# A change to a kernel

A Trainium2 kernel in raw Bass. Each change is traced through the code before it is run; then its result is given, and at the end why.

## The inputs

From the reference program:

~~~python
D_MODEL = 1024
BATCH = 1
SEQ = 128
DEPTH = 1
DEC_BATCH = 1
DEC_SEQ = 512
PAST_LEN = 256
GRID_W = 64
RET_HEADS = 4
RET_KD = D_MODEL // 8
RET_VD = D_MODEL // 4
RET_CHUNK = 128
DIFF_HEADS = 8
DIFF_HD = D_MODEL // 16
Q_BLOCK = 128
ROPE_BASE = 10000.0
N_GROUPS = 4
EXPERTS_PER_GROUP = 8
N_EXPERTS = N_GROUPS * EXPERTS_PER_GROUP
EXPERT_TOP_K = 2
EXPERT_FF = D_MODEL // 4
NORM_EPS = 1e-6
RET_QK_W = RET_HEADS * RET_KD
RET_V_W = RET_HEADS * RET_VD
DIFF_QK_W = DIFF_HEADS * 2 * DIFF_HD
DIFF_V_W = DIFF_HEADS * 2 * DIFF_HD
IN_WIDTHS = (RET_QK_W, RET_QK_W, RET_V_W, RET_V_W, DIFF_QK_W, DIFF_QK_W, DIFF_V_W, D_MODEL, D_MODEL)
IN_SPLITS = tuple(sum(IN_WIDTHS[:i + 1]) for i in range(len(IN_WIDTHS) - 1))
IN_W = sum(IN_WIDTHS)
kernel_name = 'hybrid_retention_diffattn_hmoe_diffusion_step'
F32 = jnp.float32
~~~

The reference program's inputs, by name, type and shape:

~~~text
x_prompt: float32 [1, 128, 1024]
x_sample: float32 [1, 512, 1024]
cache_diff_k: float32 [1, 1, 256, 8, 2, 64]
cache_diff_v: float32 [1, 1, 256, 8, 128]
state_ret_fwd: float32 [1, 1, 4, 128, 256]
state_ret_bwd: float32 [1, 1, 4, 128, 256]
c: float32 [1, 1024]
c_ctx: float32 [1024]
w_ada: float32 [1, 1024, 6144]
b_ada: float32 [1, 6144]
norm1_g: float32 [1, 1024]
norm2_g: float32 [1, 1024]
w_in: float32 [1, 1024, 8192]
ret_decay_fwd: float32 [1, 4]
ret_decay_bwd: float32 [1, 4]
ret_norm_g: float32 [1, 1024]
diff_lambda_q1: float32 [1, 64]
diff_lambda_k1: float32 [1, 64]
diff_lambda_q2: float32 [1, 64]
diff_lambda_k2: float32 [1, 64]
diff_subln_g: float32 [1, 128]
w_ret_o: float32 [1, 1024, 1024]
w_diff_o: float32 [1, 1024, 1024]
w_o: float32 [1, 1024, 1024]
router_group_w: float32 [1, 1024, 4]
router_group_b: float32 [1, 4]
router_expert_w: float32 [1, 1024, 32]
router_expert_b: float32 [1, 32]
moe_w_gate: float32 [1, 32, 1024, 256]
moe_w_up: float32 [1, 32, 1024, 256]
moe_w_down: float32 [1, 32, 256, 1024]
final_norm_g: float32 [1024]
~~~

## The kernel

This version passes the check below. Parts that the changes do not touch are left out, as marked.

~~~python
from contextlib import ExitStack
import numpy as np
import concourse.bass as bass
from concourse import mybir
F32 = mybir.dt.float32
F32R = mybir.dt.float32r
I32 = mybir.dt.int32
U32 = mybir.dt.uint32
ALU = mybir.AluOpType
ACT = mybir.ActivationFunctionType
AXX = mybir.AxisListType.X
P = 128
D = 1024
KC = D // P
NT = 5
PT = NT - 1
N512 = 512
N256 = 256
# ... lines 19 to 22 left out
GRP, EPG, NE, FF = 4, 8, 32, 256
# ... lines 24 to 30 left out
def host_constants():
# ... lines 32 to 51 left out
    at, off = 0, {}
    for k, v in parts.items():
        off[k] = (at, at + v.shape[1])
# ... lines 55 to 58 left out
    r["ramp128"] = np.broadcast_to(i, (P, P))
    r["ramp32"] = np.broadcast_to(np.arange(32), (P, 32))
# ... lines 61 to 68 stand in the diff
    at, roff = 0, {}
    for k, v in r.items():
# ... lines 71 to 73 left out
def build(nc, a, o, coff, roff, nconst, nroute):
    ctx = ExitStack()
    with ctx:
        sem_names = {}
        def sem(name):
            s = ctx.enter_context(nc.semaphore(name))
            sem_names[name] = s
            return s
        def sb(name, shape, dt=F32):
            return ctx.enter_context(nc.sbuf_tensor(name, shape, dt))
        KB = 256
        arena_base = -(-nc.sbuf_base // 32) * 32
        arena = sb("arena", [P, 198 * KB])
        def at(kb, n, kb_end=None):
            v = arena[:, int(kb * KB):int(kb * KB) + n]
            return v
        def split_at(name, kb, k, n, dt=F32R):
            return nc.alloc_sbuf_tensor_at(name, [P, k, n], dt, offset=arena_base + kb * 1024)
        def tiles(kb, t, n):
            return at(kb, t * n).rearrange("p (t n) -> p t n", t=t)
# ... lines 94 to 98 left out
        dq, dk, dv = tiles(0, NT, N512), tiles(10, NT, N512), tiles(20, NT, N512)
        rq, rk = tiles(30, NT, N512), tiles(40, NT, N512)
# ... lines 101 to 114 stand in the diff
        states_b = tiles(178, 4, D)
        ret = tiles(178, NT, D)
# ... lines 117 to 130 left out
        rows_t = at(62.5, P)
# ... lines 132 to 159 stand in the diff
            v = at(scr_at[0], n)
            scr_at[0] += -(-n // 8) / 32
            return v
# ... lines 163 to 167 left out
        e_max, e_idx = scratch(2 * NT).rearrange("p (k t) -> p k t", k=2), scratch(2 * NT).rearrange("p (k t) -> p k t", k=2)
        e_x, e_den = scratch(NT), scratch(NT)
# ... lines 170 to 183 stand in the diff
        assert scr_at[0] <= 198, scr_at[0]
# ... lines 185 to 189 left out
        ssq, msq, rstd = sb("ssq", [P, NT]), sb("msq", [P, NT]), sb("rstd", [P, NT])
        neg_half = sb("neg_half", [P, 48])
        cols = sb("cols", [P, 25])
# ... lines 193 to 201 left out
        var_e, ret_rstd = sb("var_e", [P, RH]), sb("ret_rstd", [P, RH])
# ... lines 203 to 209 stand in the diff
        score = [psf[:, 2 * N512:2 * N512 + KEYS], psf[:, 2 * N512 + KEYS:2 * N512 + 2 * KEYS]]
        h2_dram = nc.dram_tensor("h2_rows", [NT * P, D], F32).ap()
        gates_dram = nc.dram_tensor("gates", [2, P, NT, D], F32).ap()
        y_dram = nc.dram_tensor("y_rows", [SLOTS, D], F32).ap()
        mod_dram = nc.dram_tensor("mod_rows_dram", [2, 6 * D], F32).ap()
# ... lines 215 to 240 stand in the diff
        def unit(s, hh):
            out = []
# ... lines 243 to 268 stand in the diff
                1: [("U", 1, 0, 7), ("U", 1, 1, 4), ("RT", PT)],
# ... lines 270 to 281 left out
        for item in [x for s in ("dq0", "dk0", "dv0") for x in section(s)]:
# ... lines 283 to 288 left out
        for s, hh, half in (("rg0", 0, None), ("rg0", 1, None), ("rg1", 0, 0), ("rg1", 1, 1)):
# ... lines 290 to 298 left out
        def attention(half, work):
            for i in range(3):
                prep(4 * half, i)
            mine = [s for s in range(len(steps)) if steps[s][0] // 4 == half]
            extra = {4 * half + h: [(4 * half + h + 1, i) for i in range(3)] for h in range(3)}
            share = [work[len(work) * j // len(mine):len(work) * (j + 1) // len(mine)] for j in range(len(mine))]
            for j, s in enumerate(mine):
                h, t = steps[s]
                plan.append(("S", s))
                if j:
                    plan.append(("AT", s - 1))
                for item in share[j]:
                    emit(item)
                if t in (1, 2, 3) and h in extra:
                    prep(*extra[h][t - 1])
                if j:
                    plan.append(("PV", s - 1))
            plan.append(("AT", mine[-1]))
            plan.append(("PV", mine[-1]))
        attention(0, [x for s in ("gr0", "gr1", "gd0", "gd1") for x in section(s)])
# ... lines 319 to 342 stand in the diff
        plan.append(("R", NT - 1))
        plan.append(("L", NT - 1))
        where = {(item[:3] if item[0] == "mm" else item): n for n, item in enumerate(dense)}
        def final_engine(n):
            kind, what = dense[n][0], dense[n][1]
# ... lines 348 to 357 left out
        for item in dense:
            if item[0] == "mm" and item[1][:2] in ("dq", "dk") and item[2] < PT and item[3] == 1:
                rope_at[item[1:3]] = len(rope_at) + 1
        gate_at = {}
# ... lines 362 to 372 stand in the diff
        u_before = 0
# ... lines 374 to 386 left out
        ld_w = [sem("ld_w0"), sem("ld_w1")]
# ... lines 388 to 393 left out
        pe_dense, freed_a, freed_d = sem("pe_dense"), sem("freed_a"), sem("freed_d")
        rope_done, gate_done, merged = sem("rope_done"), sem("gate_done"), sem("merged")
        pe_u, u_read, u_keys = sem("pe_u"), sem("u_read"), sem("u_keys")
        pe_rt, rt_read, q_scaled = sem("pe_rt"), sem("rt_read"), sem("q_scaled")
        pe_sc, sc_masked, pe_o, o_read = sem("pe_sc"), sem("sc_masked"), sem("pe_o"), sem("o_read")
# ... lines 399 to 406 stand in the diff
        st_fill = sem("st_fill")
        st_h2 = [sem("st_h2_0"), sem("st_h2_1")]
        ld_x1, ld_g1, ld_route, ld_row2 = sem("ld_x1"), sem("ld_g1"), sem("ld_route"), sem("ld_row2")
        st_sq2, pool2, h2_ready, pe_h2, h2_read, pe_logits = (sem(x) for x in
# ... lines 411 to 429 left out
        def wait_freed(eng, n):
            e, v = freed[n]
            eng.wait_ge(freed_a if e == "A" else freed_d, v)
        def free(ins, n):
            ins.then_inc(freed_a if freed[n][0] == "A" else freed_d, 1)
        @block.sync
        def _(sp):
# ... lines 437 to 455 left out
                sp.dma_start(ada_ring[i % 2], a["w_ada"][0][k * P:(k + 1) * P, 2048 * r:2048 * r + 2048]).then_inc(ld_ada[i % 2], 16)
# ... lines 457 to 464 stand in the diff
                src = a["x_prompt"][0] if t == PT else a["x_sample"][0][t * P:(t + 1) * P, :]
# ... lines 466 to 472 left out
            def mod_out():
                for r in (1, 2):
                    sp.wait_ge(ada_rows, r + 1)
                    for j in range(4):
                        c0 = (4 * r + j) * N512
# ... lines 478 to 485 left out
            def fill_out():
# ... lines 487 to 493 stand in the diff
                             state_out[:, i, :].rearrange("p (h e) -> p h e", h=RH)).then_inc(st_ret, 16)
            def keys_out(half):
                c0 = N512 * half
                wait_freed(sp, where[("mm", f"dk{half}", PT)])
                sp.dma_start(o["out_k"][0, 0].rearrange("t h c d -> t (h c d)")[:, c0:c0 + N512], dk[:, PT, :]).then_inc(st_kv[half], 16)
            def values_out(half):
                c0 = N512 * half
                wait_freed(sp, where[("mm", f"dv{half}", PT)])
                sp.dma_start(o["out_v"][0, 0].rearrange("t h d -> t (h d)")[:, c0:c0 + N512], dv[:, PT, :]).then_inc(st_kv[half], 16)
            def gate_out(n):
                _, s, t, hh = dense[n]
                v = spill_at[dense[n][1:]]
# ... lines 506 to 515 stand in the diff
                sp.dma_start(ctx_v, a["cache_diff_v"][0, 0].rearrange("(t p) h d -> p t (h d)", p=P)[:, :, c0:c0 + N512]).then_inc(ld_ctx[half], 16)
            def residual():
                sp.wait_ge(pe_pv, 40)
                sp.wait_ge(st_ret, 16 * 2)
                sp.wait_ge(st_kv[0], 16 * 2)
                sp.wait_ge(st_kv[1], 16 * 2)
                for t in range(NT):
                    src = a["x_prompt"][0] if t == PT else a["x_sample"][0][t * P:(t + 1) * P, :]
                    sp.dma_start(x1[:, t, :], src).then_inc(ld_x1, 16)
                for s in range(2):
                    sp.dma_start(g1_rows[:, s, :], mod_dram[s, 2 * D:3 * D].partition_broadcast(P)).then_inc(ld_g1, 16)
            def load_gate_up(e, slot):
                for g, w in enumerate((a["moe_w_gate"], a["moe_w_up"])):
                    sp.dma_start(w_gu[slot][:, :, g, :], w[0, e].rearrange("(k p) f -> p k f", p=P)).then_inc(ld_gu[slot], 16)
            def load_down(e, slot):
                sp.dma_start(w_dn[slot], a["moe_w_down"][0, e].rearrange("(k p) n -> p k n", p=P)).then_inc(ld_dn[slot], 16)
            def load_expert(e, slot):
                load_gate_up(e, slot)
                load_down(e, slot)
            for e in plan:
# ... lines 536 to 547 left out
                    fill_out()
# ... lines 549 to 555 stand in the diff
                elif e[0] == "att_end":
# ... lines 557 to 559 left out
                elif e[0] == "dense":
# ... lines 561 to 564 left out
                    if n in unit_end:
# ... lines 566 to 568 left out
                        if item[1][:2] == "dk" and item[3] == 1:
# ... lines 570 to 585 stand in the diff
                        sp.dma_start(rw[:, :, 0:GRP], a["router_group_w"][0].rearrange("(k p) n -> p k n", p=P)).then_inc(ld_route, 16)
                        sp.dma_start(rw[:, :, GRP:36], a["router_expert_w"][0].rearrange("(k p) n -> p k n", p=P)).then_inc(ld_route, 16)
                        sp.dma_start(rb[:, 0:GRP], a["router_group_b"][0].partition_broadcast(P)).then_inc(ld_route, 16)
                        sp.dma_start(rb[:, GRP:36], a["router_expert_b"][0].partition_broadcast(P)).then_inc(ld_route, 16)
                        sp.dma_start(n2_row, a["norm2_g"][0].partition_broadcast(P)).then_inc(ld_route, 16)
                    elif item == ("T4", "m", PT, 1):
                        sp.wait_ge(pe_dense, n + 1)
                        for i in range(2):
# ... lines 594 to 609 stand in the diff
                    for i in range(2):
                        load_gate_up(into[0] + i, into[1] + i)
# ... lines 612 to 661 left out
        def _(pe):
# ... lines 663 to 687 left out
            def dense_item(n):
# ... lines 689 to 692 left out
# ... lines 693 to 717 stand in the diff
                        h, i = t, half
                        c0 = P * (h % 4)
# ... lines 720 to 730 left out
                    else:
# ... lines 732 to 737 left out
                        elif what == "od":
# ... lines 739 to 745 stand in the diff
                        mm = pe.transpose(out[:, k * P:(k + 1) * P], src[k], ident)
                mm.then_inc(pe_dense, 1)
            def update(e):
                _, u, half, b = e
# ... lines 750 to 761 left out
            def router_transposes(t):
                pe.wait_ge(h2_ready, t + 1)
                if t:
                    pe.wait_ge(h2_read, t)
# ... lines 766 to 772 stand in the diff
# ... lines 773 to 962 left out
        def _(act):
            chain = [0]
            def link(ins):
                chain[0] += 1
                ins.then_inc(act_chain, 1)
                act.wait_ge(act_chain, chain[0])
# ... lines 969 to 989 left out
            def scale_copy(dst, src, s, b=None):
                if b is None:
                    return act.activation(dst, src, ACT.Copy, scale=s)
                return act.activation(dst, src, ACT.Identity, scale=s, bias=b)
            def dense_item(n):
                item = dense[n]
                src = B(n % 2)
                if item[0] == "T4":
# ... lines 998 to 1014 left out
                    else:
                        s = 1 if t == PT else 0
                        if what == "h":
# ... lines 1018 to 1037 stand in the diff
                kind = s[:2]
                if kind in ("wr", "wd", "wo"):
                    return
                act.wait_ge(pe_dense, n + 1)
# ... lines 1042 to 1062 left out
                if s == "dq0" and t == 0:
                    act.wait_ge(dve_set, 6)
# ... lines 1065 to 1086 stand in the diff
                    for i in range(2):
                        ins = act.copy(h2T[:, 4 * i:4 * i + 4, t * P:(t + 1) * P], B(5 + i).rearrange("p (k n) -> p k n", k=4))
# ... lines 1089 to 1202 left out
        def _(dve):
            chain = [0]
            def link(ins):
                chain[0] += 1
                ins.then_inc(dve_chain, 1)
                dve.wait_ge(dve_chain, chain[0])
# ... lines 1209 to 1258 left out
            def dense_item(n):
                item = dense[n]
                src = B(n % 2)
                if item[0] == "T4":
                    if freed[n][0] != "D":
                        return
                    _, what, t, half = item
                    dve.wait_ge(pe_dense, n + 1)
                    s = 1 if t == PT else 0
                    if what in ("h", "o"):
# ... lines 1269 to 1285 stand in the diff
                _, s, t, hh = item
                kind = s[:2]
                c0 = N512 * int(s[2]) if len(s) > 2 else 0
                if kind in ("dq", "dk") and t < PT and hh == 1:
# ... lines 1290 to 1297 left out
                    for i in range(4):
                        ins = dve.tensor_tensor(tmp[i], x[:, :, :, i // 2, :], cs[i % 2], ALU.mult)
                    link(ins)
                    dve.tensor_tensor(x[:, :, :, 0, :], tmp[0], tmp[3], ALU.subtract)
                    ins = dve.tensor_tensor(x[:, :, :, 1, :], tmp[1], tmp[2], ALU.add)
                    ins.then_inc(rope_done, 1)
                elif kind == "rg":
# ... lines 1305 to 1312 left out
                    dve.tensor_tensor(ret[:, t, c0:c0 + N256], ret[:, t, c0:c0 + N256], gate_p[:, u % 2, :],
# ... lines 1314 to 1334 stand in the diff
                    m = merge_t[:, n % 2, :]
# ... lines 1336 to 1349 stand in the diff
                    dve.wait_ge(ld_row2, 16 * 4)
                    for i in range(2):
                        ins = dve.scalar_tensor_tensor(out=scale2[:, i, :], in0=scale2[:, i, :], scalar=1.0, in1=n2_row,
# ... lines 1353 to 1355 left out
                dve.wait_ge(pool2, t + 1)
# ... lines 1357 to 1371 stand in the diff
                    i = e[1]
                    dve.wait_ge(w_rounded, i + 1)
                    dve.tensor_tensor(w_lo[i % 2][:], w_raw[i % 2], w_hi[i % 2][:].bitcast(F32), ALU.subtract).then_inc(w_split, 1)
# ... lines 1375 to 1377 left out
                elif e[0] == "U":
                    _, u, half, b = e
# ... lines 1380 to 1389 left out
                    else:
                        for i in range(2):
# ... lines 1392 to 1395 left out
                            ins = dve.scalar_tensor_tensor(out=new[:, h * RV:(h + 1) * RV], in0=old[:, h * RV:(h + 1) * RV],
# ... lines 1397 to 1456 left out
            def ramp_row(ap, lead=NE):
                return ap.unsqueeze(1).to_broadcast([P, lead, ap.shape[1]])
# ... lines 1459 to 1463 left out
            dve.wait_ge(pe_logits, NT)
# ... lines 1465 to 1470 stand in the diff
                n = ramp_n
# ... lines 1472 to 1498 left out
            for t in range(1, NT):
                dve.tensor_tensor(rank_m[:, t, :], rank_m[:, t, :], cnt, ALU.add)
                link(dve.tensor_tensor(cnt_next, cnt, B(4)[:, t * NE:(t + 1) * NE], ALU.add))
# ... lines 1502 to 1510 stand in the diff
                link(ins)
# ... lines 1512 to 1530 left out
            for k in range(2):
                ins = dve.tensor_tensor(val_pair[:, k * NT:(k + 1) * NT, :], val_pair[:, k * NT:(k + 1) * NT, :],
# ... lines 1533 to 1541 left out
            def silu_up(src, par, wait, done):
                ins = dve.scalar_tensor_tensor(out=act_s[:, par, :], in0=act_t[:, par, :], scalar=1.0, in1=src[:, 0:FF],
# ... lines 1544 to 1599 left out
            def link(ins):
                chain[0] += 1
                ins.then_inc(pool_chain, 1)
                pool.wait_ge(pool_chain, chain[0])
# ... lines 1604 to 1693 left out
    main, coff, route, roff = host_constants()
# ... lines 1695 to 1701 left out
~~~

## The check

Each version is built for the chip and then run in the instruction-level simulator with its race detector on. The run must end, and the outputs must be finite and agree with the reference within bounds. A version can fail by a data race, a semaphore race, a deadlock, NaN or inf, wrong values, a read of memory that it has not written, or a refusal by the build. The simulator fills memory that was never written with NaN and refuses most reads of bytes that still belong to an earlier tile.

## Change 1, to the kernel above

~~~diff
--- before.py
+++ after.py
@@ -61,8 +61,6 @@
     r["ramp26"] = np.broadcast_to(np.arange(NPAIR), (P, NPAIR))
     r["x64"] = np.broadcast_to(64 * np.arange(1, 10), (P, 9))
     r["x128"] = np.broadcast_to(128 * np.arange(1, NPAIR), (P, NPAIR - 1))
-    e = np.arange(32)
-    r["lower"] = np.broadcast_to((e[None, :] < e[:, None]).reshape(1, -1), (P, 1024))
     r["ramp20"] = np.broadcast_to(np.arange(OVER), (P, OVER))
     r["token"] = np.arange(NT)[None, :] * P + i[:, None]
     route = np.concatenate([np.asarray(v, np.float32) for v in r.values()], 1)
@@ -101,14 +99,14 @@
         ctx_k, ctx_v = tiles(30, 2, N512), tiles(34, 2, N512)
         gate_t, gate_p = tiles(38, 4, N256), tiles(42, 2, N256)
         rope_t = tiles(82, 4, 256)
-        w_ring = [at(86 + 16 * i, KC * N512).rearrange("p (k n) -> p k n", k=KC) for i in range(2)]
         w_raw = [split_at(f"w_loaded{i}", 86 + 16 * i, KC, N256, F32)[:] for i in range(2)]
         w_lo = [split_at(f"w_low{i}", 86 + 16 * i, KC, N256) for i in range(2)]
         w_hi = [split_at(f"w_high{i}", 94 + 16 * i, KC, N256) for i in range(2)]
-        hT = at(118, KC * NT * P).rearrange("p (k t) -> p k t", k=KC)
-        h_full = split_at("h_whole", 158, KC, NT * P, F32)
-        h_hi, h_lo = split_at("h_high", 118, KC, NT * P), split_at("h_low", 158, KC, NT * P)
-        rv, oT, gd_t = tiles(138, NT, D), at(138, KC * NT * P).rearrange("p (k t) -> p k t", k=KC), tiles(138, NT, D)
+        left = {}
+        for kind, whole_kb, high_kb in (("h", 158, 118), ("o", 138, 118), ("od", 118, 178), ("m", 178, 138)):
+            left[kind] = (split_at(kind + "_whole", whole_kb, NT, D, F32), split_at(kind + "_high", high_kb, NT, D),
+                          split_at(kind + "_low", whole_kb, NT, D))
+        rv, gd_t = tiles(138, NT, D), tiles(138, NT, D)
         xn = tiles(0, NT, D)
         merge = tiles(158, NT, D)
         od = tiles(178, NT, D)
@@ -132,28 +130,26 @@
         ccol = at(63, KC * 32).rearrange("p (k m) -> p k m", k=KC)
         lam_in = at(64, 4 * DH).rearrange("p (v n) -> p v n", v=4)
         decay_e = at(65, 8 * P).rearrange("p (h n) -> p h n", h=8)
-        odT = hT
-        gr_t = tiles(118, NT, D)
         x1 = tiles(0, NT, D)
         g1_rows = tiles(20, 2, D)
-        mT = at(178, KC * NT * P).rearrange("p (k t) -> p k t", k=KC)
-        merge_t = tiles(76, 2, N512)
-        h2T = at(142, KC * NT * P).rearrange("p (k t) -> p k t", k=KC)
+        merge_t = tiles(76, 2, N256)
+        h2T = at(118, KC * NT * P).rearrange("p (k t) -> p k t", k=KC)
         scale2, shift2 = tiles(162, 2, D), tiles(170, 2, D)
-        h2, square2 = tiles(130, 2, D), at(138, D)
-        route = at(118, nroute)
+        h2 = [at(158, D), at(80, D)]
+        n2_row = h2[1]
+        assert nroute <= 2 * KB
+        route = at(78, nroute)
         R = lambda k: route[:, roff[k][0]:roff[k][1]]
-        rw = at(124, KC * 36).rearrange("p (k n) -> p k n", k=KC)
-        rb = at(125.5, 36)
-        n2_row = at(126, D)
-        w_gu = [at(k, KC * 2 * FF).rearrange("p (k g f) -> p k g f", k=KC, g=2) for k in (28, 52, 86, 162, 126, 142)]
-        w_dn = [at(k, 2 * D).rearrange("p (k n) -> p k n", k=2) for k in (44, 68, 102, 20, 110, 76)]
+        rw = at(84, KC * 36).rearrange("p (k n) -> p k n", k=KC)
+        rb = at(85.25, 36)
+        w_gu = [at(k, KC * 2 * FF).rearrange("p (k g f) -> p k g f", k=KC, g=2) for k in (28, 52, 86, 138, 162, 118)]
+        w_dn = [at(k, 2 * D).rearrange("p (k n) -> p k n", k=2) for k in (44, 68, 102, 110, 20, 154)]
         xg, xgT = tiles(178, 2, D), [at(186 + 4 * i, D).rearrange("p (k n) -> p k n", k=KC) for i in range(2)]
-        y_out = tiles(118, 2, D)
-        act_t, act_s = tiles(158, 2, FF), tiles(160, 2, FF)
+        y_out = tiles(76, 2, D)
+        act_t, act_s = tiles(134, 2, FF), tiles(136, 2, FF)
         act_a, act_aT = tiles(194, 2, FF), [at(196 + i, 2 * P).rearrange("p (k n) -> p k n", k=2) for i in range(2)]
-        g2_rows, fin_row = tiles(126, 2, D), at(134, D)
-        fin_t = tiles(142, 2, D)
+        g2_rows, fin_row = tiles(118, 2, D), at(126, D)
+        fin_t = tiles(162, 2, D)
         y1, y2 = tiles(28, NT, D), tiles(48, NT, D)
         scr_at = [178]
         def scratch(n):
@@ -170,14 +166,15 @@
         e_any = scratch(NT * NE).rearrange("p (t n) -> p t n", t=NT)
         rank_m = scratch(NT * NE).rearrange("p (t n) -> p t n", t=NT)
         prod = scratch(2 * NT * NE).rearrange("p (k t n) -> p k t n", k=2, t=NT)
-        cnt_a, cnt_b, over, over_at, over_end = [scratch(NE) for _ in range(5)]
+        cnt_a, cnt_b, over_at = [scratch(NE) for _ in range(3)]
+        pads = [scratch(NE + 16) for _ in range(3)]
+        over, over_end = pads[0][:, 16:16 + NE], pads[1][:, 16:16 + NE]
         cmp9 = scratch(NE * 9).rearrange("p (e m) -> p e m", m=9)
         cmp_r = scratch(2 * NT * 9).rearrange("p (x m) -> p x m", m=9)
         rk_s, ob_s, qq, slot, pair_i, pos_i, has = [scratch(2 * NT) for _ in range(7)]
         cmp_p = scratch(2 * NT * (NPAIR - 1)).rearrange("p (x m) -> p x m", m=NPAIR - 1)
         hot_all = scratch(2 * NT * P)
         hot_pos = hot_all.rearrange("p (x n) -> p x n", n=P)
-        low_p = hot_all[:, 0:NE * NE].rearrange("p (e f) -> p e f", e=NE)
         val_pair = scratch(2 * NT * NPAIR).rearrange("p (x n) -> p x n", n=NPAIR)
         ov_cmp = scratch(OVER * NE).rearrange("p (j e) -> p j e", j=OVER)
         ov_f, n_ov_f = scratch(OVER), scratch(1)
@@ -203,7 +200,6 @@
         mx, neg_mx = sb("mx", [P, 2]), sb("neg_mx", [P, 2, 2])
         den, rden, coef = sb("den", [P, 2, 2]), sb("rden", [P, 2, 2]), sb("coef", [P, 2])
         od_ss, od_rstd = sb("od_ss", [P, NT, AH]), sb("od_rstd", [P, NT, AH])
-        bank = [ctx.enter_context(nc.psum_tensor(f"bank{i}", [P, N512], F32)) for i in range(8)] if False else None
         ps = ctx.enter_context(nc.psum_tensor("ps", [P, 8, N512], F32))
         B = lambda i: ps[:, i, :]
         psf = ps[:].rearrange("p b n -> p (b n)")
@@ -215,26 +211,25 @@
         w_in = a["w_in"][0]
         off = dict(rq=0, rk=512, rv0=1024, rv1=1536, rg0=2048, rg1=2560, dq0=3072, dq1=3584, dk0=4096,
                    dk1=4608, dv0=5120, dv1=5632, gr0=6144, gr1=6656, gd0=7168, gd1=7680)
-        SPLIT = ["rq", "rk", "rv0", "rv1", "dq0", "dk0", "dv0", "rg0", "rg1", "gr0", "gr1", "gd0", "gd1", "dq1", "dk1", "dv1"]
-        WHOLE = ["wr0", "wr1", "wd0", "wd1", "wo0", "wo1"]
-        UNITS = [(s, hh) for s in SPLIT for hh in range(2)] + [(s, None) for s in WHOLE]
+        SECTIONS = ["rq", "rk", "rv0", "rv1", "dq0", "dk0", "dv0", "rg0", "rg1", "gr0", "gr1", "gd0", "gd1", "dq1", "dk1", "dv1",
+                    "wr0", "wr1", "wd0", "wd1", "wo0", "wo1"]
+        UNITS = [(s, hh) for s in SECTIONS for hh in range(2)]
         unit_at = {u: i for i, u in enumerate(UNITS)}
-        N_SPLIT = 2 * len(SPLIT)
+        LEFT = lambda s: {"wr": "o", "wd": "od", "wo": "m"}.get(s[:2], "h")
         def section_source(s, hh):
             if s in off:
-                c = off[s] + N256 * hh
-                return w_in[:, c:c + N256].rearrange("(k p) n -> p k n", p=P)
+                m, c = w_in, off[s]
             else:
                 m = {"wr": a["w_ret_o"], "wd": a["w_diff_o"], "wo": a["w_o"]}[s[:2]][0]
                 c = 512 * int(s[2])
-            return m[:, c:c + 512].rearrange("(k p) n -> p k n", p=P)
+            return m[:, c + N256 * hh:c + N256 * (hh + 1)].rearrange("(k p) n -> p k n", p=P)
         plan = []
         dense = []
         def put_dense(*item):
             plan.append(("dense", len(dense)))
             dense.append(item)
         def emit(item):
-            if item[0] == "cv":
+            if item[0] in ("cv", "split"):
                 plan.append(item)
             else:
                 put_dense(*item)
@@ -243,26 +238,27 @@
             i = unit_at[(s, hh)]
             for t in range(NT):
                 out.append(("mm", s, t, hh))
-                if t == 2 and i + 1 < N_SPLIT:
+                if t == 2 and i + 1 < len(UNITS):
                     out.append(("cv", i + 1))
             return out
         def section(s):
-            return unit(s, 0) + unit(s, 1) if s in off else unit(s, None)
+            return unit(s, 0) + unit(s, 1)
+        def transposed(what, t):
+            return [x for half in range(2) for x in (("T4", what, t, half), ("split", what, t, half))]
+        def with_left(what, items):
+            out = transposed(what, 0) + transposed(what, 1)
+            for item in items:
+                out.append(item)
+                if item[0] == "mm" and item[2] + 2 < NT:
+                    out += transposed(what, item[2] + 2)
+            return out
         plan.append(("cv", 0))
-        for t in range(2):
-            for half in range(2):
-                put_dense("T4", "h", t, half)
         ada_k = [(r, k) for r in (1, 2) for k in range(KC)]
         n = 0
-        for item in [x for s in ("rq", "rk", "rv0", "rv1") for x in section(s)]:
+        for item in with_left("h", unit("rq", 0)) + unit("rq", 1) + [x for s in ("rk", "rv0", "rv1") for x in section(s)]:
             emit(item)
-            if item[0] == "cv":
-                continue
-            if item[1] == "rq" and item[3] == 0 and item[2] + 2 < NT:
-                for half in range(2):
-                    put_dense("T4", "h", item[2] + 2, half)
-            n += 1
-            if n % 2 == 0 and ada_k:
+            n += item[0] == "mm"
+            if item[0] == "mm" and n % 2 == 0 and ada_k:
                 plan.append(("ada",) + ada_k.pop(0))
         UPDATES = [("b", 3), ("b", 2), ("b", 1), ("f", PT), ("b", PT), ("f", 0), ("f", 1), ("f", 2)]
         gaps = {0: [("U", 0, 0, 7), ("U", 0, 1, 4)],
@@ -319,24 +315,26 @@
         for s in ["dq1", "dk1", "dv1"]:
             for item in section(s):
                 emit(item)
-        attention(1, [x for s in ("wr0", "wr1") for x in section(s)])
+        split_o = lambda t: [("split", "o", t, half) for half in range(2)]
+        for item in split_o(0):
+            emit(item)
+        first = []
+        for item in unit("wr0", 0):
+            first += [item] + (split_o(item[2] + 1) if item[0] == "mm" and item[2] + 1 < NT else [])
+        attention(1, first + unit("wr0", 1) + section("wr1"))
         plan.append(("att_end",))
-        for s in ("wd0", "wd1"):
-            for t in range(NT):
-                if s == "wd0":
-                    put_dense("T4", "od", t, 0)
-                    put_dense("T4", "od", t, 1)
-                put_dense("mm", s, t, None)
+        for item in with_left("od", unit("wd0", 0)) + unit("wd0", 1) + section("wd1"):
+            emit(item)
+        for item in with_left("m", unit("wo0", 0)) + unit("wo0", 1):
+            emit(item)
+        for item in (("mm", "wo1", 0, 0), ("mm", "wo1", 1, 0), ("cv", len(UNITS) - 1)):
+            emit(item)
         for t in range(NT):
-            put_dense("T4", "m", t, 0)
-            put_dense("T4", "m", t, 1)
-        put_dense("mm", "wo0", 0, None)
-        for t in range(NT):
-            if t + 1 < NT:
-                put_dense("mm", "wo0", t + 1, None)
+            if t + 2 < NT:
+                put_dense("mm", "wo1", t + 2, 0)
             if t:
                 plan.append(("R", t - 1))
-            put_dense("mm", "wo1", t, None)
+            put_dense("mm", "wo1", t, 1)
             if t:
                 plan.append(("L", t - 1))
             plan.append(("N", t))
@@ -362,11 +360,19 @@
         for item in dense:
             if item[0] == "mm" and item[1][:2] == "rg":
                 gate_at[item[1:]] = len(gate_at) + 1
+        splits = [e[1:] for e in plan if e[0] == "split"]
+        split_n = {x: n + 1 for n, x in enumerate(splits)}
+        x1_done, k = {}, 0
+        for item in dense:
+            if item[0] == "mm" and item[1][:2] == "wo":
+                k += 1
+                x1_done[item[2]] = k
+        wr_items = [n for n, item in enumerate(dense) if item[0] == "mm" and item[1][:2] == "wr"]
         spill_at = {}
         for item in dense:
             if item[0] == "mm" and item[1][:2] in ("gr", "gd"):
                 spill_at[item[1:]] = len(spill_at)
-        last_of = {s: where[("mm", s, PT)] for s in SPLIT + WHOLE}
+        last_of = {s: where[("mm", s, PT)] for s in SECTIONS}
         unit_end = {n: unit_at[(item[1], item[3])] for n, item in enumerate(dense) if item[0] == "mm" and item[2] == PT}
         end_of = {i: n for n, i in unit_end.items()}
         n_u = {}
@@ -399,8 +405,8 @@
         o_stats, o_rstd, o_normed = sem("o_stats"), sem("o_rstd"), sem("o_normed")
         pe_scores, max_ready, exp_done, mixed_ready = sem("pe_scores"), sem("max_ready"), sem("exp_done"), sem("mixed_ready")
         tanh_done = sem("tanh_done")
-        w_rounded, w_split, h_rounded, h_split = sem("w_rounded"), sem("w_split"), sem("h_rounded"), sem("h_split")
-        st_gate, ld_gr, ld_gd = [sem(f"st_gate{i}") for i in range(4)], sem("ld_gr"), sem("ld_gd")
+        w_rounded, w_split, x_rounded, x_split = sem("w_rounded"), sem("w_split"), sem("x_rounded"), sem("x_split")
+        st_gate, ld_gr, ld_gd = [sem(f"st_gate{i}") for i in range(4)], [sem(f"ld_gr{i}") for i in range(4)], sem("ld_gd")
         pe_at, at_read, pe_pv, pv_read = sem("pe_at"), sem("at_read"), sem("pe_pv"), sem("pv_read")
         od_scaled, x1_ready = sem("od_scaled"), sem("x1_ready")
         st_mod, st_ret, st_kv = sem("st_mod"), sem("st_ret"), [sem("st_kv0"), sem("st_kv1")]
@@ -457,8 +463,7 @@
             def load_w(i):
                 if i >= 2:
                     sp.wait_ge(pe_dense, end_of[i - 2] + 1)
-                dst = w_raw if i < N_SPLIT else w_ring
-                sp.dma_start(dst[i % 2], section_source(*UNITS[i])).then_inc(ld_w[i % 2], 16)
+                sp.dma_start(w_raw[i % 2], section_source(*UNITS[i])).then_inc(ld_w[i % 2], 16)
             for i in range(2):
                 load_ada(i)
             for t in range(NT):
@@ -487,7 +492,7 @@
                 for i in range(OVER * BLK // (NT * P)):
                     r0 = NE * BLK + i * NT * P
                     sp.dma_start(y_dram[r0:r0 + NT * P, :].rearrange("(p k) n -> p (k n)", k=NT),
-                                 h_hi[:].bitcast(F32).rearrange("p k t -> p (k t)")).then_inc(st_fill, 16)
+                                 left["h"][1][:].bitcast(F32).rearrange("p t n -> p (t n)")).then_inc(st_fill, 16)
             def state_out_dma(i):
                 sp.wait_ge(u_read, 2 * (3 + i) + 2)
                 sp.dma_start(o[("out_ret_f", "out_ret_b")[i]][0, 0].rearrange("h d e -> d h e"),
@@ -506,10 +511,12 @@
                 c0 = N512 * int(s[2]) + N256 * hh
                 wait_freed(sp, n)
                 sp.dma_start(gates_dram[0 if s[:2] == "gr" else 1, :, t, c0:c0 + N256], gate_t[:, v % 4, :]).then_inc(st_gate[v % 4], 16)
-            def load_gates(i, dst, done):
-                for x in st_gate:
-                    sp.wait_ge(x, 16 * len(spill_at) // 4)
-                sp.dma_start(dst, gates_dram[i]).then_inc(done, 16)
+            def load_gate(v):
+                _, s, t, hh = dense[wr_items[v]]
+                c0 = N512 * int(s[2]) + N256 * hh
+                if v >= 4:
+                    wait_freed(sp, wr_items[v - 4])
+                sp.dma_start(gate_t[:, v % 4, :], gates_dram[0, :, t, c0:c0 + N256]).then_inc(ld_gr[v % 4], 16)
             def load_ctx(half):
                 c0 = N512 * half
                 sp.dma_start(ctx_k, a["cache_diff_k"][0, 0].rearrange("(t p) h c d -> p t (h c d)", p=P)[:, :, c0:c0 + N512]).then_inc(ld_ctx[half], 16)
@@ -549,7 +556,7 @@
                 elif e[0] == "N":
                     t = e[1]
                     sp.wait_ge(h2_ready, t + 1)
-                    sp.dma_start(h2_dram[t * P:(t + 1) * P, :], h2[:, t % 2, :]).then_inc(st_h2[t % 2], 16)
+                    sp.dma_start(h2_dram[t * P:(t + 1) * P, :], h2[t % 2]).then_inc(st_h2[t % 2], 16)
                 elif e == ("PV", 19):
                     sp.wait_ge(pe_pv, 20)
                     load_ctx(1)
@@ -570,16 +577,20 @@
                             keys_out(int(item[1][2]))
                         elif item[1][:2] == "dv" and item[3] == 1:
                             values_out(int(item[1][2]))
+                    if item[0] == "mm" and item[1][:2] == "wr" and wr_items.index(n) + 4 < len(wr_items):
+                        load_gate(wr_items.index(n) + 4)
                     if n == last_of["dv1"]:
-                        sp.wait_ge(pe_dense, n + 1)
-                        sp.wait_ge(st_fill, 16 * 2)
-                        load_gates(0, gr_t, ld_gr)
+                        for x in st_gate:
+                            sp.wait_ge(x, 16 * len(spill_at) // 4)
+                        for v in range(4):
+                            load_gate(v)
                     elif n == last_of["wr1"]:
                         sp.wait_ge(pe_dense, n + 1)
-                        load_gates(1, gd_t, ld_gd)
+                        sp.dma_start(gd_t, gates_dram[1]).then_inc(ld_gd, 16)
                     elif n == last_of["wo1"]:
                         sp.wait_ge(pe_dense, n + 1)
                         load_expert(2, 2)
+                        load_expert(3, 3)
                     elif n == last_of["wd1"]:
                         sp.wait_ge(pe_dense, n + 1)
                         sp.dma_start(route, a["route"]).then_inc(ld_route, 16)
@@ -594,16 +605,12 @@
                             sp.dma_start(scale2[:, i, :], mod_dram[i, 4 * D:5 * D].partition_broadcast(P)).then_inc(ld_row2, 16)
                             sp.dma_start(shift2[:, i, :], mod_dram[i, 3 * D:4 * D].partition_broadcast(P)).then_inc(ld_row2, 16)
             sp.wait_ge(h2_ready, NT)
-            load_gate_up(3, 3)
-            sp.wait_ge(x1_ready, 2 * NT)
-            load_down(3, 3)
-            sp.wait_ge(st_sq2, NT)
-            sp.wait_ge(pe_h2, NT)
+            load_expert(4, 4)
+            sp.wait_ge(pe_logits, NT)
+            load_gate_up(5, 5)
             sp.wait_ge(st_h2[0], 16 * 3)
             sp.wait_ge(st_h2[1], 16 * 2)
-            load_expert(4, 4)
-            sp.wait_ge(pe_logits, NT)
-            load_expert(5, 5)
+            load_down(5, 5)
             def pair_io(p, par, into=None):
                 if into:
                     sp.wait_ge(pe_gu, p + 1)
@@ -693,25 +700,16 @@
                 if item[0] == "mm":
                     _, s, t, hh = item
                     i = unit_at[(s, hh)]
-                    if i < N_SPLIT:
-                        if t == 0:
-                            pe.wait_ge(w_split, i + 1)
-                        if i == 0:
-                            pe.wait_ge(h_split, 2 * t + 2)
-                        for k in range(KC):
-                            for j, (x, w) in enumerate(((h_hi, w_hi), (h_hi, w_lo), (h_lo, w_hi))):
-                                mm = pe.matmul(out[:, 0:N256], x[:, k, t * P:(t + 1) * P], w[i % 2][:, k, :],
-                                               start=(k == 0 and j == 0), stop=(k == KC - 1 and j == 2))
-                    else:
-                        if t == 0:
-                            pe.wait_ge(ld_w[i % 2], 16 * (i // 2 + 1))
-                        src = {"wr": oT, "wd": odT, "wo": mT}[s[:2]]
-                        what = {"wr": "o", "wd": "od", "wo": "m"}[s[:2]]
-                        wait_freed(pe, where[("T4", what, t, 0)])
-                        wait_freed(pe, where[("T4", what, t, 1)])
-                        for k in range(KC):
-                            mm = pe.matmul(out, src[:, k, t * P:(t + 1) * P], w_ring[i % 2][:, k, :],
-                                           start=(k == 0), stop=(k == KC - 1))
+                    if t == 0:
+                        pe.wait_ge(w_split, i + 1)
+                    kind = LEFT(s)
+                    if s in ("rq", "wr0", "wd0", "wo0") and hh == 0:
+                        pe.wait_ge(x_split, split_n[(kind, t, 1)])
+                    _, x_hi, x_lo = left[kind]
+                    for k in range(KC):
+                        for j, (x, w) in enumerate(((x_hi, w_hi), (x_hi, w_lo), (x_lo, w_hi))):
+                            mm = pe.matmul(out[:, 0:N256], x[:, t, k * P:(k + 1) * P], w[i % 2][:, k, :],
+                                           start=(k == 0 and j == 0), stop=(k == KC - 1 and j == 2))
                 else:
                     _, what, t, half = item
                     if what == "prep":
@@ -739,7 +737,7 @@
                             pe.wait_ge(od_scaled, t + 1)
                             buf = od
                         else:
-                            pe.wait_ge(merged, NT + t + 1)
+                            pe.wait_ge(merged, 3 * NT + t + 1)
                             buf = merge
                         src = [buf[:, t, (4 * half + k) * P:(4 * half + k + 1) * P] for k in range(4)]
                     for k in range(4):
@@ -766,7 +764,7 @@
                 else:
                     pe.wait_ge(at_read, len(steps))
                 for k in range(KC):
-                    mm = pe.transpose(B(5 + k // 4)[:, (k % 4) * P:(k % 4 + 1) * P], h2[:, t % 2, k * P:(k + 1) * P], ident)
+                    mm = pe.transpose(B(5 + k // 4)[:, (k % 4) * P:(k % 4 + 1) * P], h2[t % 2][:, k * P:(k + 1) * P], ident)
                 mm.then_inc(pe_h2, 1)
             def logits_of(t):
                 if t == 0:
@@ -1018,20 +1016,18 @@
                             act.wait_ge(dve_set, 7)
                             for k in range(4):
                                 kk = 4 * half + k
-                                ins = scale_copy(h_full[:, kk, t * P:(t + 1) * P], src[:, k * P:(k + 1) * P],
+                                ins = scale_copy(left["h"][0][:, t, kk * P:(kk + 1) * P], src[:, k * P:(k + 1) * P],
                                                  mul1[:, kk, s:s + 1], modc[:, kk, s:s + 1])
                         elif what == "o":
                             for k in range(4):
                                 kk = 4 * half + k
-                                ins = scale_copy(oT[:, kk, t * P:(t + 1) * P], src[:, k * P:(k + 1) * P], cols[:, 16 + kk:17 + kk])
+                                ins = scale_copy(left["o"][0][:, t, kk * P:(kk + 1) * P], src[:, k * P:(k + 1) * P], cols[:, 16 + kk:17 + kk])
                         elif what == "od":
                             if t == 0:
                                 wait_freed(act, where[("mm", "wr1", PT)])
-                            ins = scale_copy(odT[:, 4 * half:4 * half + 4, t * P:(t + 1) * P],
-                                             src.rearrange("p (k n) -> p k n", k=4), cols[:, 24:25])
+                            ins = scale_copy(left["od"][0][:, t, N512 * half:N512 * (half + 1)], src, cols[:, 24:25])
                         else:
-                            ins = scale_copy(mT[:, 4 * half:4 * half + 4, t * P:(t + 1) * P],
-                                             src.rearrange("p (k n) -> p k n", k=4), 0.5)
+                            ins = scale_copy(left["m"][0][:, t, N512 * half:N512 * (half + 1)], src, 0.5)
                     free(ins, n)
                     return
                 _, s, t, hh = item
@@ -1065,22 +1061,23 @@
                 dst = {"rq": rq, "rk": rk, "rv": rv, "dq": dq, "dk": dk, "dv": dv}[kind]
                 c0 = N256 * hh + (N512 * int(s[2]) if kind == "rv" else 0)
                 free(act.copy(dst[:, t, c0:c0 + N256], src), n)
-            def high_part(n):
-                _, _, t, half = dense[n]
-                wait_freed(act, n)
-                act.copy(h_hi[:, 4 * half:4 * half + 4, t * P:(t + 1) * P],
-                         h_full[:, 4 * half:4 * half + 4, t * P:(t + 1) * P]).then_inc(h_rounded, 1)
+            def high_part(what, t, half):
+                wait_freed(act, where[("T4", what, t, half)])
+                if what == "o" and t == 0 and half == 0:
+                    act.wait_ge(st_fill, 16 * 2)
+                c = slice(N512 * half, N512 * (half + 1))
+                act.copy(left[what][1][:, t, c], left[what][0][:, t, c]).then_inc(x_rounded, 1)
             for e in plan:
                 if e[0] == "dense":
                     dense_item(e[1])
-                    if dense[e[1]][:2] == ("T4", "h"):
-                        high_part(e[1])
+                elif e[0] == "split":
+                    high_part(*e[1:])
                 elif e[0] == "N":
                     t = e[1]
-                    act.wait_ge(x1_ready, min(2 * t + 3, 2 * NT))
+                    act.wait_ge(x1_ready, x1_done[t])
                     if t:
                         act.wait_ge(st_sq2, t)
-                    act.activation(square2, x1[:, t, :], ACT.Square, accum_out=ssq[:, t:t + 1]).then_inc(st_sq2, 1)
+                    act.activation(psf[:, 3 * N512:5 * N512], x1[:, t, :], ACT.Square, accum_out=ssq[:, t:t + 1]).then_inc(st_sq2, 1)
                 elif e[0] == "R":
                     t = e[1]
                     act.wait_ge(pe_h2, t + 1)
@@ -1269,17 +1266,15 @@
                         for k in range(4):
                             kk = 4 * half + k
                             if what == "h":
-                                ins = dve.tensor_scalar(h_full[:, kk, t * P:(t + 1) * P], src[:, k * P:(k + 1) * P],
+                                ins = dve.tensor_scalar(left["h"][0][:, t, kk * P:(kk + 1) * P], src[:, k * P:(k + 1) * P],
                                                         mul1[:, kk, s:s + 1], modc[:, kk, s:s + 1], ALU.mult, ALU.add)
                             else:
-                                ins = dve.tensor_scalar(oT[:, kk, t * P:(t + 1) * P], src[:, k * P:(k + 1) * P],
+                                ins = dve.tensor_scalar(left["o"][0][:, t, kk * P:(kk + 1) * P], src[:, k * P:(k + 1) * P],
                                                         cols[:, 16 + kk:17 + kk], None, ALU.mult)
                     else:
-                        dst = odT if what == "od" else mT
                         if what == "od" and t == 0:
                             wait_freed(dve, where[("mm", "wr1", PT)])
-                        ins = dve.tensor_scalar(dst[:, 4 * half:4 * half + 4, t * P:(t + 1) * P],
-                                                src.rearrange("p (k n) -> p k n", k=4),
+                        ins = dve.tensor_scalar(left[what][0][:, t, N512 * half:N512 * (half + 1)], src,
                                                 cols[:, 24:25] if what == "od" else 0.5, None, ALU.mult)
                     free(ins, n)
                     return
@@ -1314,21 +1309,25 @@
                                       ALU.mult).then_inc(gate_done, 1)
                 elif kind == "wr":
                     dve.wait_ge(pe_dense, n + 1)
-                    dve.wait_ge(ld_gr, 16)
-                    free(dve.scalar_tensor_tensor(out=merge[:, t, c0:c0 + N512], in0=gr_t[:, t, c0:c0 + N512], scalar=1.0,
-                                                  in1=src, op0=ALU.add, op1=ALU.mult), n)
+                    v = wr_items.index(n)
+                    c0 += N256 * hh
+                    dve.wait_ge(ld_gr[v % 4], 16 * (v // 4 + 1))
+                    free(dve.scalar_tensor_tensor(out=merge[:, t, c0:c0 + N256], in0=gate_t[:, v % 4, :], scalar=1.0,
+                                                  in1=src[:, 0:N256], op0=ALU.add, op1=ALU.mult), n)
                 elif kind == "wd":
+                    c0 += N256 * hh
                     dve.wait_ge(pe_dense, n + 1)
                     dve.wait_ge(ld_gd, 16)
                     m = merge_t[:, n % 2, :]
                     if n_merged[0]:
                         dve.wait_ge(merged, n_merged[0])
                     n_merged[0] += 1
-                    free(dve.scalar_tensor_tensor(out=m, in0=gd_t[:, t, c0:c0 + N512], scalar=1.0, in1=src,
+                    free(dve.scalar_tensor_tensor(out=m, in0=gd_t[:, t, c0:c0 + N256], scalar=1.0, in1=src[:, 0:N256],
                                                   op0=ALU.add, op1=ALU.mult), n)
                     wait_freed(dve, n)
-                    dve.tensor_tensor(merge[:, t, c0:c0 + N512], merge[:, t, c0:c0 + N512], m, ALU.add).then_inc(merged, 1)
+                    dve.tensor_tensor(merge[:, t, c0:c0 + N256], merge[:, t, c0:c0 + N256], m, ALU.add).then_inc(merged, 1)
                 elif kind == "wo":
+                    c0 += N256 * hh
                     dve.wait_ge(pe_dense, n + 1)
                     dve.wait_ge(ld_x1, 16 * NT)
                     dve.wait_ge(ld_g1, 32)
@@ -1336,14 +1335,14 @@
                     if n_out[0]:
                         dve.wait_ge(x1_ready, n_out[0])
                     n_out[0] += 1
-                    free(dve.tensor_tensor(m, src, g1_rows[:, 1 if t == PT else 0, c0:c0 + N512], ALU.mult), n)
+                    free(dve.tensor_tensor(m, src[:, 0:N256], g1_rows[:, 1 if t == PT else 0, c0:c0 + N256], ALU.mult), n)
                     wait_freed(dve, n)
-                    dve.tensor_tensor(x1[:, t, c0:c0 + N512], x1[:, t, c0:c0 + N512], m, ALU.add).then_inc(x1_ready, 1)
-            def low_part(n):
-                _, _, t, half = dense[n]
-                dve.wait_ge(h_rounded, 2 * t + half + 1)
-                at_ = (slice(None), slice(4 * half, 4 * half + 4), slice(t * P, (t + 1) * P))
-                dve.tensor_tensor(h_lo[at_], h_full[at_], h_hi[at_].bitcast(F32), ALU.subtract).then_inc(h_split, 1)
+                    dve.tensor_tensor(x1[:, t, c0:c0 + N256], x1[:, t, c0:c0 + N256], m, ALU.add).then_inc(x1_ready, 1)
+            def low_part(what, t, half):
+                dve.wait_ge(x_rounded, split_n[(what, t, half)])
+                c = slice(N512 * half, N512 * (half + 1))
+                whole, high, low = left[what]
+                dve.tensor_tensor(low[:, t, c], whole[:, t, c], high[:, t, c].bitcast(F32), ALU.subtract).then_inc(x_split, 1)
             def router_input(t):
                 if t == 0:
                     dve.wait_ge(ld_route, 16 * 6)
@@ -1357,15 +1356,15 @@
                 if t >= 2:
                     dve.wait_ge(pe_h2, t - 1)
                     dve.wait_ge(st_h2[t % 2], 16 * (t // 2))
-                link(dve.scalar_tensor_tensor(out=h2[:, t % 2, :], in0=x1[:, t, :], scalar=rstd[:, t:t + 1], in1=scale2[:, i, :],
+                link(dve.scalar_tensor_tensor(out=h2[t % 2], in0=x1[:, t, :], scalar=rstd[:, t:t + 1], in1=scale2[:, i, :],
                                               op0=ALU.mult, op1=ALU.mult))
-                dve.tensor_tensor(h2[:, t % 2, :], h2[:, t % 2, :], shift2[:, i, :], ALU.add).then_inc(h2_ready, 1)
+                dve.tensor_tensor(h2[t % 2], h2[t % 2], shift2[:, i, :], ALU.add).then_inc(h2_ready, 1)
             n_read = 0
             for e in plan:
                 if e[0] == "dense":
                     dense_item(e[1])
-                    if dense[e[1]][:2] == ("T4", "h"):
-                        low_part(e[1])
+                elif e[0] == "split":
+                    low_part(*e[1:])
                 elif e[0] == "N":
                     router_input(e[1])
                 elif e[0] == "cv":
@@ -1465,6 +1464,8 @@
             link(dve.tensor_tensor(logits, B(2)[:, 0:NT * 36].rearrange("p (t n) -> p t n", t=NT),
                                    rb.unsqueeze(1).to_broadcast([P, NT, 36]), ALU.add))
             lgrp = logits[:, :, 0:GRP]
+            for x in pads:
+                dve.memset(x[:, 0:16], 0.0)
             link(dve.tensor_reduce(g_max, lgrp, AXX, ALU.max))
             dve.tensor_tensor(g_diff, lgrp, over_last(g_max, GRP), ALU.subtract).then_inc(route_d, 1)
             def first_hit(eq, values, top, idx, onehot, ramp_n):
@@ -1502,9 +1503,10 @@
                 cnt, cnt_next = cnt_next, cnt
             link(dve.tensor_tensor(cmp9, over_last(cnt, 9), ramp("x64", NE), ALU.is_gt))
             link(dve.tensor_reduce(over, cmp9, AXX, ALU.add))
-            link(dve.tensor_tensor(low_p, ramp_row(over), R("lower").rearrange("p (e f) -> p e f", e=NE), ALU.mult))
-            link(dve.tensor_reduce(over_at, low_p, AXX, ALU.add))
-            link(dve.tensor_tensor(over_end, over_at, over, ALU.add))
+            for n, (src, dst) in enumerate(((0, 1), (1, 2), (2, 1), (1, 2), (2, 1))):
+                link(dve.tensor_tensor(pads[dst][:, 16:16 + NE], pads[src][:, 16:16 + NE],
+                                       pads[src][:, 16 - 2 ** n:16 - 2 ** n + NE], ALU.add))
+            link(dve.tensor_tensor(over_at, over_end, over, ALU.subtract))
             def pick(dst, table):
                 for k in range(2):
                     ins = dve.tensor_tensor(prod[:, k, :, :], hot[:, k, :, :], table, ALU.mult)
~~~

### Trace

1. Hunks, in order.
   - Host: `lower` is dropped from the route constants.
   - Layout: `left[kind]` gives whole/high/low areas for h, o, od and m. `h2T`, `h2`, `route`, `rw`, `rb`, the weight slots, `y_out`, `act_t`, `act_s`, `g2_rows` and `fin_t` move.
   - Scratch: three 48-wide `pads` hold `over` and `over_end`, and `low_p` goes.
   - Plan: all 22 sections become two 256-column units, with new `split` events; `wo1` is scheduled by hand.
   - Bookkeeping: `split_n`, `x1_done`, `wr_items`.
   - Semaphores: `x_rounded`, `x_split`, four `ld_gr`.
   - Sync: `load_w`, `load_gate`, and the expert loads.
   - PE: three-term matmuls; `merged` target 3*NT+t+1.
   - ACT: evacuations, `high_part`, Square into PSUM banks 3 and 4.
   - DVE: evacuations, 256-wide merges, `low_part`, a prefix sum.

2. Areas in KiB. NT*D*4 bytes is 20 KiB. h: whole/low 158-178, high 118-138. o: 138-158 and 118-138. od: 118-138 and 178-198. m: 178-198 and 138-158. Each low overlays its whole element for element, and `low_part` reads `whole[:, t, c]` and writes the same columns. That is element-aligned in place.

3. Does o high overwrite h high too early? ACT writes it at `split o 0`, after all dv1 items. For those ACT ran `act.wait_ge(pe_dense, n + 1)`, so every h matmul is complete. The fill DMA also reads 118-138; `act.wait_ge(st_fill, 16 * 2)` closes that. Merge at 158 is written only after a wr matmul completed, later than the last read of h low.

4. Does od high destroy `od`, which also sits at 178? `high_part("od", t, half)` writes tile t, columns 512*half to 512*half+511. The transpose read exactly those columns. `wait_freed(act, where[("T4", what, t, half)])` follows an evacuation that waited `pe_dense`. For t=0 half=0 it touches 178-180, while half 1 is at 180-182 and stays intact. Od whole at 118 replaces o high: PE matmuls complete in program order, as the Trainium skill's TensorE page states, so a completed od transpose puts all wr matmuls behind it.

5. Is m safe? m high at 138 lies on `gd_t`, with the same tile layout. T4 m for t waits `merged` at 15+t+1. wd makes 20 increments in four runs of five, so value 16 means all four quarters of t=0 are merged and `gd_t[:,0,:]` has been read. t=2 waits for 18 and t=4 for 20. m whole at 178 lies on od high, read by wd matmuls that precede T4 m on PE.

6. Split counting: `split_n` numbers splits in plan order; ACT and DVE both process them in that order. First trip: h (0,0), (0,1), (1,0), (1,1) give 1 to 4; mm rq t=0 waits 2, t=1 waits 4, t=2 waits 6 after its transposes are emitted. For o, h used ten, so t=0 waits 12 and t=4 waits 20. Each split precedes the matmul that needs it, so no cycle forms. Later units reread finished data.

7. Weights: 44 units. `unit(wo0,1)` emits cv 42; the hand list emits cv 43 after two wo1 hh0 items. Slot 1 was last used by unit 41, whose end `load_w(43)` waits for. The final wo1 hh0 tile comes at t=2 of the loop, before t=4 hh1, and hh1 starts at t=0 with `w_split` 44 already planned. Unit 42 uses slot 0, so interleaving 42 and 43 is sound.

8. `x1_done`: wo0 gives 1-10; wo1 (0,0), (1,0), (2,0) give 11-13; (0,1) gives 14. Hence `x1_done[0]`=14; then (3,0)=15, (1,1)=16, (4,0)=17, (2,1)=18, (3,1)=19, (4,1)=20. All precede their N event, so no deadlock.

9. Square now writes `psf[:, 3*512:5*512]`, fp32, legal from ACT. Dense uses banks 0 and 1, logits bank 2, h2 transposes 5 and 6. Score used banks 2 to 4, but attention is behind `x1_ready`. Consecutive squares wait `st_sq2`. The count matmul into bank 4 needs routing, which needs every logit.

10. Small buffers: `merge_t` 76-78, route 78-80, h2[1]/`n2_row` 80-84, `rw` 84-85.125, `rb` 85.25-85.39, raw weights from 86. Old route spanned 118-124, at most 1536 words, minus 1024 leaves 512, so the assert holds if that layout was disjoint. `n2_row` is read by DVE at t=0 and overwritten by the same engine at t=1, behind the `link` wait of t=0. The six `ld_route` transfers remain.

11. Expert slots: gu2 86-102, dn2 102-110, gu3 138-154, dn3 110-118 are loaded after the last wo1 matmul: free. gu4 162-178 (scale2, shift2) and dn4 20-28 (g1 rows) follow `h2_ready` NT. gu5 118-134 (h2T) follows `pe_logits` NT; dn5 154-162 (h2[0]) also follows both `st_h2` counts. The late g2/fin loads sit in left-out lines. They now lie in slot 5 instead of slot 4, and both slots are used together in a pair. Y_out over route matches the former overlap at 118; the h2[1] store must finish before any gather from `h2_dram`.

12. Gate ring: 20 wr items, four slots. Load v waits `freed` of v-4; DVE waits 16*(v//4+1): v=0 needs 16, v=7 needs 32, v=19 needs 80. The first four follow full `st_gate` counts. Could w_gu[0] at 28-44 overwrite `gate_t` 38-42 while v=16..19 are being read? Sync waited only for freed item 15 and, at last wr1, `pe_dense`. The expert load's place is left out. `residual` waits `pe_pv` 40, and PV 39 comes after all wr items in the plan. Whether that carries DVE's reads depends on unprinted AT/PV handshakes; step 39 plausibly waits for DVE work planned after those items. It stays open as a possibility.

13. Prefix sum: pads 0→1 shift 1, 1→2 shift 2, 2→1 shift 4, 1→2 shift 8, 2→1 shift 16. The lowest index is 0, zeroed by memset, and each pass is linked. The result in pads[1] is the inclusive sum `over_end`; subtracting `over` equals the old f<e sum. Scratch grows by 80 words, 320 bytes; the total cannot be formed.

14. Forecast: lifetimes, counts and arithmetic agree on the printed lines. The riskiest new access with a printed closer is od high over `od`, closed by `wait_freed(act, where[("T4", what, t, half)])`. The remaining doubt is the gate ring against the first expert load, a race only if the unprinted handshakes fail to cover it. A pass is the more likely result.

Verdict before the run: it passes the check (chance of passing: 73 in 100).

### Result

The version failed with a data race.

~~~text
RaceCondition: Single-core race (core 0)
WRITE(arena) without proper synchronization with prior op READ(arena) which is DVE instruction #622, but this WRITE is only synchronized with DVE instructions through #621. The current op is SDMA packets on HWDGE queue of SP (qSPDynamicHW) engines 0,1,2,3,4,5,6,7,8,9,10,11,12,13,14,15 (#175 on engine 0).
Prior Instruction I-10783 : DVE TensorScalarPtr wait:S[ld_gr2]>=80 out=[dt.float32@arena_set+44288:[[50688, 128], [1, 256]]] in=[dt.float32@arena_set+10240:[[50688, 128], [1, 256]], 1, dt.float32@ps_set:[[4096, 128], [1, 256]]] op0=AluOpType.add reverse0=False op1=AluOpType.mult reverse1=False apply_transpose=False is_tensor_scalar_addr=False is_scalar_tensor_tensor=True is_tensor_tensor_scan=False negate_second_output=False  update:S[freed_d]++1
Current Instruction I-382 :  SP DMACopy out=[dt.float32@arena_set+7168:[[50688, 128], [512, 8], [1, 256]]] in=[dt.float32@in_moe_w_gate_set:[[256, 128], [32768, 8], [1, 256]]] queue=qSPDynamicHW mode=Copy oob_is_err=True cce_op=AluOpType.bypass single_packet=False ant_dge_precooked=True  update:S[ld_gu0]+=16
~~~

## Trying a fix

Step 12 left this open, and the message settles it: the DVE read with `S[ld_gr2]>=80` at 10240 words is v=18 in `gate_t` at 40 KiB, and the SP write at 7168 words is `w_gu[0]` at 28. SP must wait for DVE's release of the last wr item, which also covers v=19.

~~~diff
--- before.py
+++ after.py
@@ -586,4 +586,5 @@
                             load_gate(v)
                     elif n == last_of["wr1"]:
+                        wait_freed(sp, n)
                         sp.wait_ge(pe_dense, n + 1)
                         sp.dma_start(gd_t, gates_dram[1]).then_inc(ld_gd, 16)
~~~

DVE frees the wr items in order, so the count of the last one covers v=18 and v=19, and the hook precedes `att_end` in the plan. The load of v=19 was issued after item 15, so the wait should not deadlock. The load of expert 0 is left out; it likely follows this hook, because its slot also covers `ctx_k`. A second fault among the moved late buffers could still show. Chance of passing: 82 in 100.

The patched version passed the check.

The run confirms that the last `wr` release closes the reported race and that the wait does not deadlock; it was not run on a chip. The patch cures the fault. The load of expert 0 is in left-out lines; that the race is gone shows that it comes after this hook on SP. The patch also holds back the `gd_t` load, which needed only `pe_dense`, until DVE has freed the last `wr` item. `residual` would be another place for the wait if the load of expert 0 follows it, which the printed lines do not show.

## Why change 1 failed

A matmul's completion does not show that DVE has read the gates that it merges with the product; DVE's own count, `freed_d`, does, or an increment that is ordered after it. The code and the message give this rule. Before the change the `wr` gates lay in `gr_t`, outside expert slot 0. A chip could be harmed too: the Trainium skill's overview says unsynced concurrent access to the same memory is a real hazard, though no chip run is shown here.

The trace in hindsight. Step 12 found the exact pair of buffers and left the order open, but leaned the wrong way: "step 39 plausibly waits for DVE work planned after those items". The message shows that it does not carry the read of v=18.

The printed lines suggested a tighter bound. The final `pe.matmul` raises `pe_dense` before DVE evacuates, and two alternating dense banks would force only the item two earlier, v=17, to be freed; PE's own wait for that is in left-out lines. Items 18 and 19 stay open. Neither freed item 15 nor `pe_dense` of the last item covers DVE's reads of them, and `residual` lists `pe_pv`, `st_ret` and `st_kv` but no `freed_d`. The patched version adds that count at the last `wr1` item.

Step 14 then ranked a pass first while this order was unproved.

To carry over. When a buffer gets a new use, check that the next write into its bytes is ordered after the reading engine's last reads, by that engine's own count or by one that follows it. A matmul-done semaphore covers that engine's reads only as far as PE itself had waited for them before that matmul, as it does when it reuses a bank.
